# A change to a kernel

A Trainium2 kernel in raw Bass. Each change is traced through the code before it is run; then its result is given, and at the end why.

## The inputs

From the reference program:

~~~python
D_MODEL = 1024
BATCH = 1
SEQ = 256
DEPTH = 2
GRID_W = 64
CTX_LEN = 256
EPS = 1e-6
ROPE_THETA = 10000.0
Q_BLOCK = 128
FOURIER_WIDTH = D_MODEL // 4
FOURIER_GROUPS = 4
FOURIER_GROUP_DIM = FOURIER_WIDTH // FOURIER_GROUPS
DIFF_WIDTH = D_MODEL - FOURIER_WIDTH
DIFF_HEAD_DIM = 64
DIFF_V_DIM = 2 * DIFF_HEAD_DIM
DIFF_HEADS = DIFF_WIDTH // DIFF_V_DIM
IN_WIDTH_EVEN = 3 * DIFF_WIDTH + FOURIER_WIDTH
ATTN_SCALE = DIFF_HEAD_DIM ** -0.5
LAMBDA_STD = 0.1
CONV_WIDTH = 31
D_FF = -(-8 * D_MODEL // (3 * 256)) * 256
N_A_LAYERS = DEPTH // 2
N_B_LAYERS = DEPTH - N_A_LAYERS
D_RNN = D_MODEL
RG_HEADS = 4
RG_BLOCK = D_RNN // RG_HEADS
CONV_W = 4
RG_C = 8.0
HEAD_DIM = 128
N_HEADS = D_MODEL // HEAD_DIM
D_ATT = N_HEADS * HEAD_DIM
MOBA_BLOCK = 256
MOBA_TOPK = 3
Q_CHUNK = 16
NEG_INF = -1e30
_drawn_inputs = setup_inputs
def setup_inputs(seed=0):
    out = dict(first_inputs(seed))
    for name, value in second_inputs(seed + 1).items():
        if name != "x":
            out[name + "_2"] = value
    return out
def setup_inputs(seed=0):
    import zlib
    import numpy as np
    out = dict(_drawn_inputs(seed))
    spreads = {}
    factors = {'ev_lambda_q2': 8.0,
     'od_pw1_b': 8.0,
     'od_dw_b': 6.042,
     'od_ln_g': 3.55,
     'od_ln_b': 7.726,
     'od_pw2_b': 5.187,
     'norm_g_2': 5.685,
     'rg_conv_b_2': 7.574,
     'rg_b_a_2': 8.0,
     'rg_b_x_2': 8.0,
     'kv_norm_g_2': 8.0,
     'kv_mod_b_2': 8.0,
     'final_norm_g_2': 2.795}
    for name, (base, spread) in spreads.items():
        noise = np.random.default_rng([zlib.crc32(name.encode()), seed]).standard_normal(out[name].shape)
        drawn = base * np.exp(spread * noise) if base else spread * noise
        out[name] = jnp.asarray(drawn.astype(out[name].dtype))
    for name, factor in factors.items():
        out[name] = (out[name] * factor).astype(out[name].dtype)
    return out
~~~

## The kernel

This version passes the check below. Parts that the changes do not touch are left out, as marked.

~~~python
from contextlib import ExitStack
import concourse.bass as bass
from concourse import mybir
F32 = mybir.dt.float32
R32 = mybir.dt.float32r
BF16 = mybir.dt.bfloat16
ALU = mybir.AluOpType
ACT = mybir.ActivationFunctionType
AX_X = mybir.AxisListType.X
P = 128
D = 1024
KT = D // P
S = 256
# ... lines 14 to 19 left out
SUB_SCALE = 1.0 - 0.2
# ... lines 21 to 23 left out
RG_CONV = 4
# ... lines 25 to 30 left out
ADA0 = 8
# ... lines 32 to 53 left out
COL = {}
# ... lines 55 to 57 left out
        COL[_name] = _g * P + _r
# ... lines 59 to 86 left out
def build(nc, t_in, out):
    with ExitStack() as ctx:
        sems = {}
        def sem(name):
            if name not in sems:
                sems[name] = ctx.enter_context(nc.semaphore(name))
            return sems[name]
# ... lines 94 to 96 left out
        def place(name, shape, offset, dtype=F32):
            return nc.alloc_sbuf_tensor_at(name, shape, dtype, offset=ARENA + offset)
        KB = 1024
# ... lines 100 to 104 left out
        BIG = 116 * KB
# ... lines 106 to 109 left out
        xn = place("xn", [P, NT, D], S1)
# ... lines 111 to 121 left out
        ident = small("ident", [P, P])
        ones = small("ones", [P, P])
        pcol = small("pcol", [P, 5 * P])
        mcol = small("mcol", [P, 20 * KT])
        mcol_ctx = small("mcol_ctx", [P, 2 * KT])
        silu_c = small("silu_c", [P, 3, KT])
        four_g = small("four_g", [P, 2, 2, P])
        rope = small("rope", [P, NT, 2, 32])
# ... lines 130 to 136 left out
        lam_tmp = small("lam_tmp", [P, 8])
        mx = small("mx", [P, 2, 2])
        nb = small("nb", [P, 2, 2])
        esum = small("esum", [P, 2, 2])
        rsum = small("rsum", [P, 2, 2])
        sp_c = small("sp_c", [P, 8, KT])
# ... lines 143 to 149 stand in the diff
        ctxT_hi = place("ctxT_hi", [P, KT, S], BIG + 32 * KB, R32)
        ctxT_lo = place("ctxT_lo", [P, KT, S], BIG + 40 * KB, R32)
        qT = place("qT", [P, HEADS, S], BIG)
        kT = place("kT", [P, HEADS, KEYS], BIG + 6 * KB)
        v_tok = place("v_tok", [P, 4, DIFF_W], BIG + 18 * KB)
        f_tok = place("f_tok", [P, NT, S], BIG + 30 * KB)
        rope_cos = place("rope_cos", [P, 512], 196 * KB)
        rope_sin = place("rope_sin", [P, 512], 198 * KB)
        rot = place("rot", [P, 2, 512], S1)
# ... lines 159 to 184 left out
        RUP = S + RG_CONV - 1
# ... lines 186 to 206 left out
        bank = [ctx.enter_context(nc.psum_tensor(f"bank{i}", [P, 512], F32)) for i in range(8)]
# ... lines 208 to 214 left out
        def pc(name, k=0, n=1):
            return pcol[:, COL[name] + k:COL[name] + k + n]
# ... lines 217 to 220 left out
        def _(sp):
            def load_unit(u, parts, i=None):
                n = u + ADA0
                if n >= N_LAND:
                    if n - N_LAND < ADA0:
                        sp.wait_ge(sem("ada0_used"), n - N_LAND + 1)
                    else:
                        sp.wait_ge(s_lo, at(n - N_LAND - ADA0 + 1, i, 6))
                slot = n % N_LAND
                for view, src in parts(w_land[slot]):
                    sp.dma_start(view, src).then_inc(landed[slot], 16)
# ... lines 232 to 237 left out
            def cols_pair(wa, ca, wb, cb, j):
                def parts(land):
                    v = land[:, :].rearrange("p (k n) -> p k n", k=4)
                    return [(v[:, :, 256 * h:256 * h + 256], kview(w)[:, 4 * j:4 * j + 4, bass.ds(c, 256)])
                            for h, (w, c) in enumerate(((wa, ca), (wb, cb)))]
# ... lines 243 to 248 left out
            ada = t_in["ada_w"]
            w_in = t_in["ev_w_in"][0]
            def rows(name, src, n, g, r):
                sp.dma_start(prow[r:r + n, g, :], src).then_inc(sem(f"prow{g}"), 16)
            def as_rows(name):
                h = t_in[name]
# ... lines 255 to 259 left out
            def load_rows(g):
                r = 0
                for name, n in ROW_GROUPS[g]:
                    if name == "od_dw_w_a":
                        src = as_rows("od_dw_w")[0:n, :]
                    elif name == "od_dw_w_b":
                        src = as_rows("od_dw_w")[P:P + n, :]
                    elif name in ("mod_b_2_0", "mod_b_2_1"):
                        layer = int(name[-1])
                        src = as_rows("mod_b_2")[n * layer:n * layer + n, :]
                    else:
                        src = as_rows(name)
                    rows(name, src, n, g, r)
# ... lines 273 to 289 stand in the diff
                       lambda j: cols_half(w_in, 768, j), lambda j: cols_half(w_in, 1280, j),
                       lambda j: cols_half(w_in, 1792, j)]
            for c in range(5):
# ... lines 293 to 298 stand in the diff
                    for g in range(4):
                        r = 64 * (g % 2)
                        sp.dma_start(four_w[r:r + 64, g // 2, r:r + 64], t_in["ev_fourier_w"][0, g]).then_inc(sem("four_in"), 16)
            def load_dense(stage, w, n_cols):
                for c in range(n_cols // 512):
                    for j in range(2):
                        load_unit(BASE[stage] + 2 * c + j, cols_half(w, 512 * c, j))
            def load_ffn(layer, loops):
                w1, w3, w2 = (t_in[n][layer] for n in ("ffn_w1", "ffn_w3", "ffn_w2"))
# ... lines 308 to 311 left out
                for n in loops:
                    with sp.Fori(0, n) as i:
# ... lines 314 to 321 left out
            load_dense("out", t_in["ev_w_out"][0], D)
# ... lines 323 to 327 left out
            load_pairs("pw1", t_in["od_pw1_w"][0])
            load_dense("pw2", t_in["od_pw2_w"][0], D)
            load_ffn(1, (5,))
            load_dense("rg_in", t_in["rg_w_in_2"][0], 2 * D)
            load_dense("rg_out", t_in["rg_w_out_2"][0], D)
            load_dense("kv", t_in["w_kv_2"], 2 * D)
            load_dense("att_in", t_in["att_w_in_2"][0], 2 * D)
            load_dense("att_out", t_in["att_w_out_2"][0], D)
            for t in range(NT):
                sp.wait_ge(sem("result"), t + 1)
                sp.dma_start(out[0, t * P:(t + 1) * P, :], xn[:, t, :]).then_inc(sem("stored"), 16)
# ... lines 339 to 344 stand in the diff
            pool.wait_ge(sem("ones"), 2)
            def pow_half(stage, n):
                pool.wait_ge(*seen("ms", stage, 1))
                pool.tensor_tensor(rstd[:, 0:n], ms[:, 0:n], neg_half[:, 0:n], ALU.pow).then_inc(sem("rstd"), 1)
            def pow_tiles(stage):
# ... lines 350 to 359 left out
            ada = [t_in["ada_w"][n] for n in range(2)]
            mod = [t_in["mod_w_2"][n] for n in range(2)]
            pow_half("n_x", NT)
            pow_half("n_ctx", NT)
            for q in range(3):
                load_job(q, ada[0], (q + 2) * D, range(2))
                if q == 2:
                    pool.wait_ge(sem("rot"), 16)
                    pool.dma_start(dft[:, :, :], t_in["k_dft"].rearrange("(t p) n -> p t n", p=P)).then_inc(sem("dft_in"), 16)
                load_job(q, ada[0], (q + 2) * D, range(2, 4))
            load_job(3, ada[0], 5 * D, range(2))
            pool.wait_ge(sem("rot"), 16)
            pool.dma_start(mask[:, :], t_in["k_mask"]).then_inc(sem("mask_in"), 16)
# ... lines 373 to 389 left out
            for n in range(2 * NT):
                t, cols = n // 2, slice(512 * (n % 2), 512 * (n % 2) + 512)
                pool.tensor_tensor(x[:, t, cols], x[:, t, cols], bias_gate[:, cols], ALU.add).then_inc(sem("x_bias"), 1)
# ... lines 393 to 406 left out
            for n, name in enumerate(("rg_w_a_2", "rg_w_x_2")):
                pool.wait_ge(s_step, 8 * 16 - 2 + 2 * n)
                pool.dma_start(rg_w[n][:, :, :, :], t_in[name][0].rearrange("h (k p) j -> p h k j", p=P)).then_inc(sem(f"rg_w{n}"), 16)
# ... lines 410 to 422 left out
        def _(act):
            def split_hi(u, i=None):
                if u >= UNITS:
                    return
                n = u + ADA0
# ... lines 428 to 430 left out
                act.activation(w_hi[u % N_SPLIT][:, :], w_land[n % N_LAND][:, :], ACT.Copy).then_inc(s_hi, 1)
            def norm_square(stage, src, junk):
                for t in range(NT):
                    act.activation(junk[:, t, :], src[:, t, :], ACT.Square,
# ... lines 435 to 443 left out
            def full_hi(stage, full, hi, ks=range(KT)):
                for n, k in enumerate(ks):
                    act.wait_ge(*seen("full", stage, n + 1))
                    act.activation(hi[:, k, :], full[:, k, :], ACT.Copy).then_inc(sem("hi"), 1)
            def tile_hi(stage, full, hi, unit, residual_steps=None):
                for n in range(NT * KT):
# ... lines 450 to 455 left out
                    act.activation(hi[:, k, t * P:t * P + P], full[:, k, t * P:t * P + P], ACT.Copy).then_inc(sem("hi"), 1)
            def gate_copy(stage, dst=None, b=4):
                dst = gate if dst is None else dst
                act.wait_ge(*seen("gmm", stage, 1))
                for h in range(2):
                    act.activation(dst[:, 512 * h:512 * h + 512], bank[b + h][:, :], ACT.Copy).then_inc(sem("gate"), 1)
# ... lines 462 to 478 stand in the diff
                n = turned[0]
                turned[0] += 1
                act.wait_ge(sem("turn"), n + 1)
                act.activation(dst[:, h0:h0 + nh, tok:tok + P],
                               bank[(4, 6)[n % 2]][:, 0:nh * P].rearrange("p (h s) -> p h s", h=nh),
                               ACT.Copy).then_inc(sem("turn_out"), 1)
            def turns(c):
                if c in (0, 1):
                    for t in range(NT):
                        turn_copy(qT, 4 * c, 4 - 2 * c, t * P)
                if c in (2, 3):
                    for src in range(2):
# ... lines 491 to 496 stand in the diff
                    act.wait_ge(*seen("rstd", "n_x", 1))
                    norm_square("n_ctx", ctx_x, ctx_junk)
                if c == 1:
                    act.wait_ge(sem("four_gmm"), 1)
                    act.activation(four_g[:, :, :, :].rearrange("p c f n -> p (c f n)"), bank[2][:, :], ACT.Copy).then_inc(sem("four_gs"), 1)
# ... lines 502 to 510 left out
                if c == 2:
                    act.wait_ge(s_used, 6)
                    for t in range(NT):
                        act.activation(k_ctx[:, t, :], bank[2 + t][:, :], ACT.Copy).then_inc(sem("in_act"), 1)
                if c == 3:
                    act.wait_ge(s_used, 8)
                    act.wait_ge(sem("turn"), 8)
                    for t in range(NT):
                        act.activation(k_ctx[:, t, 0:256], bank[2 + t][:, 0:256], ACT.Copy).then_inc(sem("in_act"), 1)
                        act.activation(v_tok[:, t, 0:256], bank[2 + t][:, 256:512], ACT.Copy).then_inc(sem("in_act"), 1)
                if c == 4:
                    for src, tile in ((0, NT), (1, 0)):
                        act.wait_ge(*((sem("in_lat"), 3) if src == 0 else (s_used, 10)))
                        for t in range(NT):
                            act.activation(v_tok[:, tile + t, 256:768], bank[2 * src + t][:, :], ACT.Copy).then_inc(sem("in_act"), 1)
            for f in range(2):
                act.wait_ge(sem("four_ft"), f + 1)
                act.activation(ftT[:, f, :], bank[4 + f][:, :], ACT.Copy).then_inc(sem("four_fts"), 1)
            ITS = [(h, t) for h in range(HEADS) for t in range(NT)]
            def exps(n):
                for c in range(2):
# ... lines 532 to 534 left out
                    act.activation(prob[:, n % 2, c, :], bank[2 * (n % 2) + c][:, :], ACT.Exp, scale=0.125,
                                   bias=nb[:, n % 2, c:c + 1], accum_out=esum[:, n % 2, c:c + 1]).then_inc(sem("d_exp"), 1)
            def head_out(n):
                h, t = ITS[n]
                act.wait_ge(sem("d_pv"), n + 1)
                act.activation(o_tok[:, t, h * P:h * P + P], bank[6 + n % 2][:, 0:P], ACT.Copy,
                               scale=rsum[:, n % 2, 0:1]).then_inc(sem("d_o"), 1)
            exps(0)
            act.wait_ge(sem("four_y"), 1)
            for f in range(2):
                act.activation(xT_hi[:, HEADS + f, :], bank[6][:, 256 * f:256 * f + 256], ACT.Copy).then_inc(sem("four_hi"), 1)
            for n in range(len(ITS)):
# ... lines 547 to 551 left out
                act.activation(diffT[:, n % 2, :, :].rearrange("p k s -> p (k s)"), bank[4 + n % 2][:, :], ACT.Copy).then_inc(sem("d_diffT"), 1)
# ... lines 553 to 570 left out
            def ffn(layer, loops):
# ... lines 572 to 574 left out
                def silu(c, u, i=None):
                    act.wait_ge(s_used, at(u + 2, i, 6))
                    for t in range(NT):
                        act.activation(silu_g[:, t, :], bank[t][:, 0:256], ACT.Silu).then_inc(sem("silu_g"), 1)
                def hidden_hi(c, i=None):
                    act.wait_ge(sem("h_turn"), at(off + c + 1, i, 2))
                    act.activation(hT_hi[:, :, :].rearrange("p k s -> p (k s)"), bank[6][:, :], ACT.Copy).then_inc(sem("hT_hi"), 1)
# ... lines 582 to 604 left out
            def rows_out(stage, dst, chunks):
                for c in chunks:
# ... lines 607 to 612 left out
                    for t in range(NT):
                        act.activation(dst[:, t, :], bank[2 * (c % 2) + t][:, :], ACT.Copy).then_inc(sem(f"{stage}_tok"), 1)
                    yield c
            tile_hi("n_pw1", xfull, xT_hi, BASE["pw1"] + 2, 4)
            for c in rows_out("pw1", ag_tok, range(4)):
# ... lines 618 to 620 left out
                for e in range(2):
                    act.activation(sig[:, e, :], bank[5][:, 256 * e:256 * e + 256], ACT.Sigmoid,
                                   bias=pc("od_pw1_b", KT + 2 * c + e)).then_inc(sem("pw1_sig"), 1)
                if c >= 1:
                    act.wait_ge(sem("conv_pe"), c)
                for e in range(2):
                    for n in range(PE_TAPS):
                        w = COL["od_dw_w_a"] + (CONV - PE_TAPS + n) * KT + 2 * c + e
                        act.activation(tap_diag[e][:, n, :], ident[:, :], ACT.Copy, scale=pcol[:, w:w + 1]).then_inc(sem("tap_diag"), 1)
# ... lines 630 to 632 left out
            for k in range(KT):
                act.wait_ge(sem("ln_norm"), k + 1)
                act.activation(xfull[:, k, :], csq[:, k, :], ACT.Silu, scale=pc("od_ln_g", k),
                               bias=pc("od_ln_b", k)).then_inc(sem("full"), 1)
                act.wait_ge(*seen("full", "ln", k + 1))
                act.activation(xT_hi[:, k, :], xfull[:, k, :], ACT.Copy).then_inc(sem("hi"), 1)
# ... lines 639 to 649 left out
            def rg_rows(c):
# ... lines 651 to 653 left out
                for t in range(NT):
                    act.activation(rg_tok[:, t, :], bank[2 * (c % 2) + t][:, :], ACT.Copy).then_inc(sem("rg_in_tok"), 1)
            def rg_turned(c, func=ACT.Copy):
                act.wait_ge(sem("rg_in_turn"), c + 1)
                for g in range(2):
                    k = 4 * (c % 2) + 2 * g
                    dst = ru_pad[:, k:k + 2, RG_CONV - 1:RUP] if c < 2 else gT[:, k:k + 2, :]
                    act.activation(dst, bank[4 + g][:, :].rearrange("p (k s) -> p k s", k=2), func).then_inc(sem("rg_turned"), 1)
            def rg_sigmoids(g):
                n, h = RG_GROUPS[g]
                act.wait_ge(sem("rg_gates"), g + 1)
                for e in range(2):
                    k = 2 * h + e
                    dst, b = ((r_gate, "rg_b_a_2"), (i_gate, "rg_b_x_2"))[n]
                    act.activation(dst[:, k, :], bank[6 + g % 2][:, 256 * e:256 * e + 256], ACT.Sigmoid,
                                   bias=pc(b, k)).then_inc(sem("rg_sig"), 1)
                if n == 0:
                    act.wait_ge(sem("rg_conv"), RG_CONV * 4 * (h // 2 + 1))
                    for k in (2 * h, 2 * h + 1):
                        act.wait_ge(sem("rg_sig"), rg_sigs(0, k))
                        act.activation(b_seq[:, k, :], r_gate[:, k, :], ACT.Tanh, scale=sp_c[:, 7, k:k + 1]).then_inc(sem("rg_th"), 1)
# ... lines 675 to 702 left out
            for k in range(0, 4, 2):
                act.activation(gT[:, k:k + 2, :], gT[:, k:k + 2, :], ACT.Silu).then_inc(sem("rg_g"), 1)
# ... lines 705 to 709 left out
            def copies(stage, c, dst):
# ... lines 711 to 714 left out
                for t in range(NT):
                    if c < 2:
                        if c == 1:
                            act.wait_ge(sem(f"{stage}_turn"), t + 1)
                        act.activation(a_tok[:, t, :], bank[2 * (c % 2) + t][:, :], ACT.Copy).then_inc(sem(f"{stage}_tok"), 1)
# ... lines 720 to 723 left out
            for stage, dst, turned_dst in (("kv", av, akT), ("att_in", ag, aqT)):
                if stage == "att_in":
                    full_hi("n_att", kv_full, xT_hi)
                for c in range(4 if stage == "kv" else 2):
                    copies(stage, c, dst)
                    if c < 2:
                        for t in range(NT):
                            n = 2 * c + t
                            act.wait_ge(sem(f"{stage}_turn"), n + 1)
                            act.activation(turned_dst[:, 4 * c:4 * c + 4, t * P:t * P + P],
                                           bank[4 + n % 2][:, :].rearrange("p (h s) -> p h s", h=4),
                                           ACT.Copy).then_inc(sem(f"{stage}_turned"), 1)
# ... lines 736 to 745 left out
            def gate_rows(c):
                act.wait_ge(s_used, base + 2 * c + 2)
                for t in range(NT):
                    act.activation(ag[:, t, 512 * (c - 2):512 * (c - 2) + 512], bank[t][:, :], ACT.Copy).then_inc(sem("att_in_rows"), 1)
            split_hi(base + 6)
            a_exp(0)
            for n, (h, t) in enumerate(A_ITS):
# ... lines 753 to 757 left out
                act.activation(apT[:, n % 2, 0:t + 1, :].rearrange("p k s -> p (k s)"),
                               bank[4 + n % 2][:, 0:(t + 1) * P], ACT.Copy).then_inc(sem("a_apT"), 1)
# ... lines 760 to 770 left out
            for c in range(2):
                for t in range(NT):
                    part = ag[:, t, 512 * c:512 * c + 512]
                    act.activation(part, part, ACT.Silu).then_inc(sem("ag_silu"), 1)
            for k in range(KT):
                act.wait_ge(*seen("tr", "ao", 4 * (k // 2) + 4))
                act.activation(xT_hi[:, k, :], bank[4 + k // 2][:, 256 * (k % 2):256 * (k % 2) + 256], ACT.Copy).then_inc(sem("hi"), 1)
# ... lines 778 to 780 left out
        def _(dve):
            count = [0]
            def link(ins):
                count[0] += 1
                ins.then_inc(sem("dve_chain"), 1)
                dve.wait_ge(sem("dve_chain"), count[0])
            def split_lo(u, i=None):
# ... lines 788 to 791 left out
                dve.tensor_tensor(w_lo[u % N_SPLIT][:, :], w_land[n % N_LAND][:, :],
                                  w_hi[u % N_SPLIT][:, :].bitcast(F32), ALU.subtract).then_inc(s_lo, 1)
# ... lines 794 to 809 left out
            def job_cols(q, i=None):
                v = JOBS[q]
                dve.wait_ge(s_red, at(q + 1, i, 1))
                if i is None:
                    dst, bias = mcol[:, v * KT:v * KT + KT], pcol[:, v * KT + (32 if v >= V_MOD0 else 0):][:, 0:KT]
                else:
                    dst = mcol[:, bass.ds(i * KT + v * KT, KT)]
                    bias = pcol[:, bass.ds(i * KT + (v * KT + (32 if v >= V_MOD0 else 0)), KT)]
                dve.tensor_tensor(dst, COLS[:, 0:KT], bias, ALU.add).then_inc(s_cols, 1)
            def norm_stats(stage, src, dst, n=NT, width=D):
                dve.wait_ge(*seen("ss", stage, n))
                dve.tensor_scalar(ms[:, 0:n], ss[:, 0:n], 1.0 / width, EPS, ALU.mult, ALU.add).then_inc(sem("ms"), 1)
                dve.wait_ge(*seen("rstd", stage, 1))
                if dst is not None:
                    for t in range(NT):
                        dve.tensor_scalar(dst[:, t, :], src[:, t, :], rstd[:, t:t + 1], None, ALU.mult).then_inc(sem("xn"), 1)
            def mod_cols(g, v_scale):
                link(dve.scalar_tensor_tensor(out=a_col[:, :], in0=mc(v_scale), scalar=1.0, in1=g, op0=ALU.add, op1=ALU.mult))
            def full_lo(stage, full, hi, lo, banks, a, b, ks=range(KT), turns=2 * KT, whole=False):
                if whole:
                    dve.wait_ge(*seen("tr", stage, turns))
                def low(n):
                    dve.wait_ge(*seen("hi", stage, n + 1))
                    dve.tensor_tensor(lo[:, ks[n], :], full[:, ks[n], :], hi[:, ks[n], :].bitcast(F32),
                                      ALU.subtract).then_inc(sem("lo"), 1)
                for n, k in enumerate(ks):
                    if not whole and k % 2 == 0:
                        dve.wait_ge(*seen("tr", stage, 2 * k + 4))
                    src = banks[k // 2][:, 256 * (k % 2):256 * (k % 2) + 256]
# ... lines 839 to 846 left out
            def gate_diag(stage, col, dst=None):
                g = (gate if dst is None else dst)[:, :].rearrange("p (k f) -> p k f", k=KT)
                dve.tensor_tensor(g, ident[:, :].unsqueeze(1).broadcast_to([P, KT, P]),
                                  col.unsqueeze(2).broadcast_to([P, KT, P]), ALU.mult).then_inc(sem("diag"), 1)
            parts_done = [0]
            def residual(c, t, b, wait):
# ... lines 853 to 856 left out
                link(dve.tensor_tensor(part, bank[b][:, :], gate[:, cols], ALU.mult))
                dve.tensor_tensor(x[:, t, cols], x[:, t, cols], part, ALU.add).then_inc(sem("xres"), 1)
            def tile_mean(stage, t, squares):
                dve.wait_ge(*seen("ss", stage, squares))
                mean_sq = ms[:, t:t + 1]
                if stage == "n_rg":
                    dve.tensor_scalar(mean_sq, ss[:, t:t + 1], 1.0 / D, EPS, ALU.mult, ALU.add).then_inc(sem("ms"), 1)
                else:
                    link(dve.tensor_tensor(mean_sq, ss[:, 2 * t:2 * t + 1], ss[:, 2 * t + 1:2 * t + 2], ALU.add))
                    dve.tensor_scalar(mean_sq, mean_sq, 1.0 / D, EPS, ALU.mult, ALU.add).then_inc(sem("ms"), 1)
            def tile_normed(stage, t):
                dve.wait_ge(*seen("rstd", stage, t + 1))
                dve.tensor_scalar(xn[:, t, :], x[:, t, :], rstd[:, t:t + 1], None, ALU.mult).then_inc(sem("xn"), 1)
            def tile_operand(stage, full, hi, lo, shift, banks, between, unit, squares=2 * NT):
                def low(n):
# ... lines 872 to 874 left out
                    dve.tensor_tensor(lo[:, k, cols], full[:, k, cols], hi[:, k, cols].bitcast(F32),
                                      ALU.subtract).then_inc(sem("lo"), 1)
                for n in range(NT * KT):
# ... lines 878 to 886 left out
                        split_lo(unit)
                    if n % 4 == 0:
                        dve.wait_ge(*seen("tr", stage, n + 4))
                    dve.tensor_scalar(full[:, k, t * P:t * P + P], bank[banks[t][k // 4]][:, P * (k % 4):P * (k % 4) + P],
                                      a_col[:, k:k + 1], mc(shift, k, 1), ALU.mult, ALU.add).then_inc(sem("full"), 1)
# ... lines 892 to 927 stand in the diff
                link(dve.tensor_tensor(sp_c[:, 3, :], sp_c[:, 1, :], sp_c[:, 4, :], ALU.mult))
                link(dve.tensor_tensor(sp_c[:, 4, :], sp_c[:, 3, :], sp_c[:, 3, :], ALU.mult))
                link(dve.tensor_scalar(sp_c[:, 5, :], sp_c[:, 4, :], 1.0 / 17, 1.0 / 15, ALU.mult, ALU.add))
                for n in range(13, 0, -2):
                    link(dve.tensor_tensor(sp_c[:, 5, :], sp_c[:, 5, :], sp_c[:, 4, :], ALU.mult))
                    link(dve.tensor_scalar(sp_c[:, 5, :], sp_c[:, 5, :], 1.0 / n, None, ALU.add))
                link(dve.tensor_tensor(sp_c[:, 5, :], sp_c[:, 5, :], sp_c[:, 3, :], ALU.mult))
                link(dve.scalar_tensor_tensor(out=sp_c[:, 5, :], in0=sp_c[:, 5, :], scalar=2.0, in1=sp_c[:, 2, :],
                                              op0=ALU.mult, op1=ALU.add))
                dve.tensor_scalar(sp_c[:, 7, :], sp_c[:, 5, :], -RG_C, None, ALU.mult).then_inc(sem("sp_done"), 1)
# ... lines 938 to 947 left out
            dve.wait_ge(sem("rope_in"), 16)
            def rotate(src, t, n):
                m = n // 64
                v = src[:, 0:n].rearrange("p (m h d) -> p m h d", m=m, h=2)
                c4 = rope_cos[:, 0:n].rearrange("p (m h d) -> p m h d", m=m, h=2)
                s4 = rope_sin[:, 0:n].rearrange("p (m h d) -> p m h d", m=m, h=2)
                v2 = src[:, 0:n].rearrange("p (m d) -> p m d", d=32)
                o4 = rot[:, t, 0:n].rearrange("p (m h d) -> p m h d", m=m, h=2)
                for dst, which in ((rope_cos, 0), (rope_sin, 1)):
                    ins = dve.tensor_tensor(dst[:, 0:n].rearrange("p (m d) -> p m d", d=32), v2,
                                            rope[:, t, which, :].unsqueeze(1).broadcast_to([P, 2 * m, 32]), ALU.mult)
                    link(ins)
                dve.tensor_tensor(o4[:, :, 0, :], c4[:, :, 0, :], s4[:, :, 1, :], ALU.subtract).then_inc(sem("rot"), 1)
                dve.tensor_tensor(o4[:, :, 1, :], s4[:, :, 0, :], c4[:, :, 1, :], ALU.add).then_inc(sem("rot"), 1)
            plan = [((s_used, 2), 0, 512, 0), ((s_used, 4), 2, 256, 2), ((sem("in_lat"), 1), 0, 512, 4),
                    ((sem("in_lat"), 2), 0, 256, 8)]
            def take(c):
# ... lines 965 to 968 left out
                for t in range(NT):
                    if c or t:
                        dve.wait_ge(sem("rot"), 4 * c + 2 * t)
                    rotate(bank[b + t], t, n)
                    if c == 1:
                        dve.tensor_copy(f_tok[:, t, :], bank[b + t][:, 256:512]).then_inc(sem("f_tok"), 1)
                    if c == 3:
                        dve.tensor_copy(v_tok[:, NT + t, 0:256], bank[b + t][:, 256:512]).then_inc(sem("v_lat"), 1)
# ... lines 977 to 982 stand in the diff
                    lambda k: mcol_ctx[:, k:k + 1], whole=True)
            split_lo(5)
            take(1)
            job_units(0, range(1))
            split_lo(6)
# ... lines 988 to 1006 left out
            for f in range(2):
                dve.wait_ge(sem("four_hi"), 2)
                dve.tensor_tensor(xT_lo[:, HEADS + f, :], bank[6][:, 256 * f:256 * f + 256],
                                  xT_hi[:, HEADS + f, :].bitcast(F32), ALU.subtract).then_inc(sem("four_lo"), 1)
            job_cols(2)
            def head_square(n):
# ... lines 1013 to 1017 left out
                dve.tensor_tensor_reduce(sq_junk[:, n % 2, :], o, o, 1.0, 0.0, ALU.mult, ALU.add,
                                         ss[:, t * HEADS + h:t * HEADS + h + 1]).then_inc(sem("ss"), 1)
            for n, (h, t) in enumerate(ITS):
# ... lines 1021 to 1030 left out
                dve.scalar_tensor_tensor(out=diff[:, b, :], in0=prob[:, b, 1, :], scalar=rsum[:, b, 1:2],
                                         in1=prob[:, b, 0, :], op0=ALU.mult, op1=ALU.add).then_inc(sem("d_diff"), 1)
# ... lines 1033 to 1037 left out
            for t in range(NT):
                o = o_tok[:, t, :].rearrange("p (h e) -> p h e", h=HEADS)
                dve.tensor_tensor(o, o, rstd[:, t * HEADS:t * HEADS + HEADS].unsqueeze(2).broadcast_to([P, HEADS, P]),
                                  ALU.mult).then_inc(sem("xn"), 1)
# ... lines 1042 to 1066 left out
            def ffn(layer, loops, first_job, left):
# ... lines 1068 to 1074 left out
                def hidden_lo(c, i=None):
                    dve.wait_ge(sem("hT_hi"), at(off + c + 1, i, 2))
                    dve.tensor_tensor(hT_lo[:, :, :].rearrange("p k s -> p (k s)"), bank[6][:, :],
                                      hT_hi[:, :, :].rearrange("p k s -> p (k s)").bitcast(F32),
                                      ALU.subtract).then_inc(sem("hT_lo"), 1)
# ... lines 1080 to 1133 left out
            def conv_taps(c):
                dve.wait_ge(sem("pw1_glu"), 2 * c + 2)
                for tap in range(CONV - PE_TAPS):
                    for k in (2 * c, 2 * c + 1):
                        src = u_pad[:, k, tap:tap + S]
# ... lines 1139 to 1147 left out
            def conv_whole(c):
                dve.wait_ge(sem("conv_pe"), c + 1)
                for k in (2 * c, 2 * c + 1):
                    dve.wait_ge(sem("conv"), last_step[k])
                    dve.tensor_tensor(conv[:, k, :], conv[:, k, :], bank[6][:, 256 * (k % 2):256 * (k % 2) + 256],
                                      ALU.add).then_inc(sem("conv_whole"), 1)
# ... lines 1154 to 1213 left out
            for c in range(2):
# ... lines 1215 to 1221 left out
                for tap in range(RG_CONV):
                    w = COL["rg_conv_w_2"] + tap * KT
                    for e in range(4):
                        k = 4 * c + e
                        src = ru_pad[:, k, tap:tap + S]
# ... lines 1227 to 1236 left out
            for k in range(KT):
# ... lines 1238 to 1242 left out
                dve.scalar_tensor_tensor(out=b_seq[:, k, :], in0=y_full[:, k, :], scalar=1.0, in1=b_seq[:, k, :],
                                         op0=ALU.add, op1=ALU.mult).then_inc(sem("rg_m"), 1)
# ... lines 1245 to 1252 left out
            def rg_low(k):
                dve.wait_ge(*seen("hi", "rg", k + 1))
                dve.tensor_tensor(xT_lo[:, k, :], y_full[:, k, :], xT_hi[:, k, :].bitcast(F32),
                                  ALU.subtract).then_inc(sem("lo"), 1)
# ... lines 1257 to 1322 left out
            for k in range(KT):
                dve.wait_ge(*seen("hi", "ao", k + 1))
                dve.tensor_tensor(xT_lo[:, k, :], bank[4 + k // 2][:, 256 * (k % 2):256 * (k % 2) + 256],
                                  xT_hi[:, k, :].bitcast(F32), ALU.subtract).then_inc(sem("lo"), 1)
# ... lines 1327 to 1332 left out
            for t in range(NT):
                if t == 1:
                    tile_normed("n_last", 1)
                dve.wait_ge(*seen("xn", "n_last", t + 1))
                dve.tensor_tensor(xn[:, t, :], xn[:, t, :], last_gate[:, :], ALU.mult).then_inc(sem("result"), 1)
        @block.tensor
        def _(pe):
# ... lines 1340 to 1345 left out
            def half(u, j, hi, lo, banks, last=None, ready=None, ts=range(NT), ks=range(4), part=False):
                wh = w_hi[u % N_SPLIT][:, :].rearrange("p (k n) -> p k n", k=4)
                wl = w_lo[u % N_SPLIT][:, :].rearrange("p (k n) -> p k n", k=4)
                for t in ts:
                    for k in ks:
# ... lines 1351 to 1354 left out
                        kt = 4 * j + k
# ... lines 1356 to 1362 left out
            def turn_norm(stage, src, banks):
                pe.wait_ge(*seen("xn", stage, NT))
                for k in range(KT):
                    for t in range(NT):
                        pe.transpose(banks[k // 2][:, 256 * (k % 2) + t * P:256 * (k % 2) + t * P + P],
                                     src[:, t, k * P:k * P + P], ident[:, :]).then_inc(sem("tr"), 1)
            def turn_tile(stage, t, banks):
                pe.wait_ge(*seen("xn", stage, t + 1))
                for k in range(KT):
                    pe.transpose(bank[banks[t][k // 4]][:, P * (k % 4):P * (k % 4) + P],
                                 xn[:, t, k * P:k * P + P], ident[:, :]).then_inc(sem("tr"), 1)
            def first_chunk(stage, u, banks, turned=False):
                if not turned:
# ... lines 1376 to 1382 left out
            def gate_mm(stage, src=None, b=4):
                src = gate if src is None else src
                pe.wait_ge(*seen("diag", stage, 1))
                for h in range(2):
                    ins = pe.matmul(bank[b + h][:, :], ones[:, :], src[:, 512 * h:512 * h + 512], start=True, stop=True)
# ... lines 1388 to 1396 left out
            def job_reduce(q, i=None):
                pe.wait_ge(s_step, at(8 * q + 8, i, 8))
                if q >= 1:
                    pe.wait_ge(s_cols, at(q, i, 1))
                for k in range(KT):
                    ins = pe.matmul(COLS[:, k:k + 1], job_sum[:, k * P:k * P + P], ones[:, 0:1], start=True, stop=True)
# ... lines 1403 to 1434 stand in the diff
                for src in range(1 if c < 2 else 2):
                    for t in range(NT):
                        n = turned[0]
                        turned[0] += 1
                        if src == 0:
                            pe.wait_ge(sem("rot"), rot_need - 2 * (1 - t))
                        else:
                            pe.wait_ge(sem("in_act"), {2: t + 1, 3: 2 + 2 * t + 1}[c])
                        if n >= 2:
                            pe.wait_ge(sem("turn_out"), n - 1)
                        buf = rot if src == 0 else k_ctx
                        for h in range(nh):
# ... lines 1447 to 1453 stand in the diff
                for side, (event, b) in enumerate(events[c]):
                    for name, n in bank_read[event]:
                        pe.wait_ge(sem(name), n)
                    for j in range(2):
                        u = 2 * c + j
# ... lines 1459 to 1464 left out
                        ins = half(u, j, hi, lo, bank[b:b + 2], last, "n_x" if c == 0 else None)
                    if last is None:
                        ins.then_inc(sem("in_lat"), 1)
                    if c == 1:
                        pe.wait_ge(*seen("full", "n_ctx", KT))
                    if c >= 1 and side == 0:
                        turn_heads(c - 1)
# ... lines 1472 to 1478 stand in the diff
                                            start=True, stop=True)
                    ins.then_inc(sem("four_gmm"), 1)
                    turn_norm("n_ctx", ctx_x, bank[4:8])
                    pe.wait_ge(sem("four_gs"), 1)
            pe.wait_ge(sem("dft_in"), 16)
            pe.wait_ge(sem("f_tok"), 2)
            pe.wait_ge(sem("turn_out"), 12)
            for f in range(2):
                for t in range(NT):
                    ins = pe.matmul(bank[4 + f][:, :], f_tok[:, t, f * P:f * P + P], dft[:, t, :], start=t == 0, stop=t == NT - 1)
# ... lines 1489 to 1498 left out
            def turn_diff(n):
# ... lines 1500 to 1502 left out
                for k in range(4):
                    ins = pe.transpose(bank[4 + n % 2][:, k * P:k * P + P], diff[:, n % 2, k * P:k * P + P], ident[:, :])
# ... lines 1505 to 1536 left out
            pe.wait_ge(*seen("xn", "sub", NT))
            for h in range(HEADS):
                for t in range(NT):
                    pe.transpose(bank[2 + h // 2][:, 256 * (h % 2) + t * P:256 * (h % 2) + t * P + P],
                                 o_tok[:, t, h * P:h * P + P], ident[:, :]).then_inc(sem("tr"), 1)
# ... lines 1542 to 1808 left out
def constants():
    import numpy as np
    ident = np.eye(P, dtype=np.float32)
# ... lines 1812 to 1816 left out
    rope = np.stack([np.cos(ang), np.sin(ang)], axis=1).astype(np.float32)
# ... lines 1818 to 1843 left out
~~~

## The check

Each version is built for the chip and then run in the instruction-level simulator with its race detector on. The run must end, and the outputs must be finite and agree with the reference within bounds. A version can fail by a data race, a semaphore race, a deadlock, NaN or inf, wrong values, a read of memory that it has not written, or a refusal by the build. The simulator fills memory that was never written with NaN and refuses most reads of bytes that still belong to an earlier tile.

## Change 1, to the kernel above

~~~diff
--- before.py
+++ after.py
@@ -143,7 +143,9 @@
         prow = place("prow", [P, 5, P], 112 * KB)
         ctx_x = place("ctx_x", [P, NT, D], BIG)
         ctx_full = place("ctx_full", [P, KT, S], BIG)
-        ada_rows = place("ada_rows", [2, 2 * D], BIG + 8 * KB)
+        ada_rows = place("ada_rows", [P, 2, 512], BIG + 8 * KB)
+        silu_pad = place("silu_pad", [P, KT, 32], BIG + 12 * KB)
+        ada_sel = place("ada_sel", [P, 4], BIG + 13 * KB)
         ctx_junk = place("ctx_junk", [P, NT, D], BIG + 18 * KB)
         lam_in = place("lam_in", [P, 4, 64], BIG + 16 * KB)
         lam_junk = place("lam_junk", [P, 2, 64], BIG + 17 * KB)
@@ -273,17 +275,12 @@
                     r += n
             sp.dma_start(ident[:, :], t_in["k_ident"]).then_inc(sem("ident_in"), 16)
             load_rows(0)
-            sp.dma_start(x[:, :, :], t_in["x"][0].rearrange("(t p) d -> p t d", p=P)).then_inc(sem("x_in"), 16)
             for n in range(4):
                 load_unit(n - ADA0, rows_pair(ada[0], n * 256))
-            load_rows(1)
+            sp.dma_start(x[:, :, :], t_in["x"][0].rearrange("(t p) d -> p t d", p=P)).then_inc(sem("x_in"), 16)
             for n in range(4, 6):
                 load_unit(n - ADA0, rows_pair(ada[0], (n - 4) * 256, D))
-            for g in (2, 3, 4):
-                load_rows(g)
-            sp.dma_start(rope[:, :, :, :], t_in["k_rope"].rearrange("(t p) c d -> p t c d", p=P)).then_inc(sem("rope_in"), 16)
-            for n, name in enumerate(("ev_lambda_q1", "ev_lambda_k1", "ev_lambda_q2", "ev_lambda_k2")):
-                sp.dma_start(lam_in[:, n, :], t_in[name][0:1, :].broadcast_to([P, 64])).then_inc(sem("lam_in"), 16)
+            load_rows(1)
             for n in range(6, ADA0):
                 load_unit(n - ADA0, rows_pair(ada[0], (n - 4) * 256, D))
             in_cols = [lambda j: cols_half(w_in, 0, j), lambda j: cols_pair(w_in, 512, w_in, 3 * DIFF_W, j),
@@ -293,6 +290,11 @@
                 for j in range(2):
                     load_unit(2 * c + j, in_cols[c](j))
                 if c == 0:
+                    for g in (2, 3, 4):
+                        load_rows(g)
+                    sp.dma_start(rope[:, :, :, :], t_in["k_rope"].rearrange("(t p) c d -> p t c d", p=P)).then_inc(sem("rope_in"), 16)
+                    for n, name in enumerate(("ev_lambda_q1", "ev_lambda_k1", "ev_lambda_q2", "ev_lambda_k2")):
+                        sp.dma_start(lam_in[:, n, :], t_in[name][0:1, :].broadcast_to([P, 64])).then_inc(sem("lam_in"), 16)
                     sp.dma_start(ctx_x[:, :, :], t_in["ctx"][0].rearrange("(t p) d -> p t d", p=P)).then_inc(sem("ctx_in"), 16)
                     sp.dma_start(four_c[:, :, :], t_in["k_dft64"].rearrange("c p n -> p c n")).then_inc(sem("four_in"), 16)
                     sp.wait_ge(sem("four_zero"), 1)
@@ -339,6 +341,7 @@
             sp.wait_ge(sem("stored"), 16 * NT)
         @block.gpsimd
         def _(pool):
+            pool.memset(silu_pad[:, :, :], 0.0).then_inc(sem("silu_zero"), 1)
             pool.memset(ones[:, :], 1.0).then_inc(sem("ones"), 1)
             pool.memset(neg_half[:, :], -0.5).then_inc(sem("ones"), 1)
             pool.memset(four_w[:, :, :], 0.0).then_inc(sem("four_zero"), 1)
@@ -462,17 +465,17 @@
             act.wait_ge(sem("cols_in"), 1)
             act.activation(silu_c[:, :, :], pcol[:, COL["c"]:COL["c"] + 24].rearrange("p (c k) -> p c k", c=3),
                            ACT.Silu).then_inc(sem("silu_c"), 1)
+            act.wait_ge(sem("silu_zero"), 1)
+            act.activation(silu_pad[:, :, 0:2], pcol[:, COL["c"]:COL["c"] + 16].rearrange("p (c k) -> p k c", c=2),
+                           ACT.Silu).then_inc(sem("silu_pad"), 1)
             act.wait_ge(sem("x_in"), 16)
             norm_square("n_x", x, xn)
             split_hi(0)
             split_hi(1)
+            act.wait_ge(sem("ada0_used"), ADA0 // 2)
+            act.activation(ada_rows[:, 0, :], bank[0][:, :], ACT.Copy).then_inc(sem("ada0_rows"), 1)
             act.wait_ge(sem("ada0_used"), ADA0)
-            for n in range(4):
-                act.activation(ada_rows[:, 512 * n:512 * n + 512], bank[n][0:2, :], ACT.Copy).then_inc(sem("ada0_rows"), 1)
-            act.wait_ge(sem("lam_dot"), 2)
-            act.activation(lam_tmp[:, 2:4], lam_tmp[:, 0:2], ACT.Exp).then_inc(sem("lam_exp"), 1)
-            act.wait_ge(sem("sp_abs"), 1)
-            act.activation(sp_c[:, 1, :], sp_c[:, 0, :], ACT.Exp, scale=-1.0).then_inc(sem("sp_exp"), 1)
+            act.activation(ada_rows[:, 1, 256:512], bank[1][:, 256:512], ACT.Copy).then_inc(sem("ada0_rows"), 1)
             full_hi("n_x", xfull, xT_hi)
             turned = [0]
             def turn_copy(dst, h0, nh, tok):
@@ -491,6 +494,11 @@
                         for t in range(NT):
                             turn_copy(kT, 4 * (c - 2), 4 - 2 * (c - 2), (S if src == 0 else 0) + t * P)
             for c in range(5):
+                if c == 2:
+                    act.wait_ge(sem("lam_dot"), 2)
+                    act.activation(lam_tmp[:, 2:4], lam_tmp[:, 0:2], ACT.Exp).then_inc(sem("lam_exp"), 1)
+                    act.wait_ge(sem("sp_abs"), 1)
+                    act.activation(sp_c[:, 1, :], sp_c[:, 0, :], ACT.Exp, scale=-1.0).then_inc(sem("sp_exp"), 1)
                 split_hi(2 * c + 2)
                 if c == 0:
                     act.wait_ge(sem("ctx_in"), 16)
@@ -892,36 +900,49 @@
                     if k >= 1:
                         low(n - 1)
                 low(NT * KT - 1)
-            for g in range(5):
+            def rows_turned(g, src):
                 dve.wait_ge(sem("prow_tr"), g + 1)
                 n = sum(k for _, k in ROW_GROUPS[g])
-                dve.tensor_copy(pcol[:, g * P:g * P + n], bank[4 + g % 4][:, 0:n]).then_inc(sem("cols_in"), 1)
-                if g == 0:
-                    norm_stats("n_x", x, xn)
+                dve.tensor_copy(pcol[:, g * P:g * P + n], src[:, 0:n]).then_inc(sem("cols_in"), 1)
+            dve.wait_ge(sem("ident_in"), 16)
+            by_group = ident[:, :].rearrange("p (e h m) -> p e h m", e=2, h=2)
+            dve.tensor_tensor(ada_sel[:, :].rearrange("p (h c) -> p h c", h=2), by_group[:, 0, :, 0:2], by_group[:, 1, :, 0:2],
+                              ALU.add).then_inc(sem("ada_sel"), 1)
+            rows_turned(0, bank[4])
+            norm_stats("n_x", x, xn)
+            rows_turned(1, bank[5])
             split_lo(0)
             split_lo(1)
-            dve.wait_ge(sem("lam_in"), 64)
-            dve.wait_ge(sem("cols_in"), 5)
-            for n in range(2):
-                dve.tensor_tensor_reduce(lam_junk[:, n, :], lam_in[:, 2 * n, :], lam_in[:, 2 * n + 1, :], 1.0, 0.0,
-                                         ALU.mult, ALU.add, lam_tmp[:, n:n + 1]).then_inc(sem("lam_dot"), 1)
-            lam = pc("rg_lambda_2", 0, KT)
-            link(dve.tensor_scalar(sp_c[:, 2, :], lam, -1.0, 0.0, ALU.mult, ALU.max))
-            dve.scalar_tensor_tensor(out=sp_c[:, 0, :], in0=sp_c[:, 2, :], scalar=2.0, in1=lam,
-                                     op0=ALU.mult, op1=ALU.add).then_inc(sem("sp_abs"), 1)
-            dve.wait_ge(sem("lam_exp"), 1)
-            link(dve.tensor_tensor(lam_tmp[:, 4:5], lam_tmp[:, 3:4], lam_tmp[:, 2:3], ALU.subtract))
-            link(dve.tensor_scalar(lam_tmp[:, 5:6], lam_tmp[:, 4:5], -(1.0 - SUB_SCALE), None, ALU.add))
-            dve.wait_ge(sem("ada0_tr"), 16)
-            turned = bank[0][:, 0:32].rearrange("p (v c) -> p v c", c=2)
-            dve.tensor_tensor(mcol[:, 0:2 * KT], turned[:, :, 0], pcol[:, 0:2 * KT], ALU.add).then_inc(sem("ada0_cols"), 1)
-            dve.tensor_tensor(mcol_ctx[:, :], turned[:, :, 1], pcol[:, 0:2 * KT], ALU.add).then_inc(sem("ada0_cols"), 1)
+            dve.wait_ge(sem("ada0_used"), ADA0)
+            dve.tensor_copy(ada_rows[:, 1, 0:256], bank[1][:, 0:256]).then_inc(sem("ada0_rows1"), 1)
+            dve.wait_ge(sem("ada0_tr"), 8)
+            dve.wait_ge(sem("cols_in"), 2)
+            turned = bank[2][:, 0:32].rearrange("p (v b h c) -> p v h b c", v=2, b=4, h=2)
+            bias0 = pcol[:, 0:2 * KT].rearrange("p (v h b) -> p v h b", v=2, h=2)
+            for n, dst in enumerate((mcol[:, 0:2 * KT], mcol_ctx[:, :])):
+                dve.tensor_tensor(dst.rearrange("p (v h b) -> p v h b", v=2, h=2), turned[:, :, :, :, n], bias0,
+                                  ALU.add).then_inc(sem("ada0_cols"), 1)
             dve.wait_ge(sem("ada0_cols"), 2)
             mod_cols(pc("mix_norm_g", 0, KT), 1)
             link(dve.scalar_tensor_tensor(out=b_col[:, :], in0=mcol_ctx[:, KT:2 * KT], scalar=1.0,
                                           in1=pc("mix_norm_g", 0, KT), op0=ALU.add, op1=ALU.mult))
             full_lo("n_x", xfull, xT_hi, xT_lo, bank[4:8], lambda k: a_col[:, k:k + 1], lambda k: mc(0, k, 1))
+            def lambda_dots():
+                for g in range(2, 5):
+                    rows_turned(g, bank[3][:, P * (g - 2):P * (g - 1)])
+                dve.wait_ge(sem("lam_in"), 64)
+                for n in range(2):
+                    dve.tensor_tensor_reduce(lam_junk[:, n, :], lam_in[:, 2 * n, :], lam_in[:, 2 * n + 1, :], 1.0, 0.0,
+                                             ALU.mult, ALU.add, lam_tmp[:, n:n + 1]).then_inc(sem("lam_dot"), 1)
+                dve.wait_ge(sem("cols_in"), 5)
+                lam = pc("rg_lambda_2", 0, KT)
+                link(dve.tensor_scalar(sp_c[:, 2, :], lam, -1.0, 0.0, ALU.mult, ALU.max))
+                dve.scalar_tensor_tensor(out=sp_c[:, 0, :], in0=sp_c[:, 2, :], scalar=2.0, in1=lam,
+                                         op0=ALU.mult, op1=ALU.add).then_inc(sem("sp_abs"), 1)
             def softplus_lambda():
+                dve.wait_ge(sem("lam_exp"), 1)
+                link(dve.tensor_tensor(lam_tmp[:, 4:5], lam_tmp[:, 3:4], lam_tmp[:, 2:3], ALU.subtract))
+                link(dve.tensor_scalar(lam_tmp[:, 5:6], lam_tmp[:, 4:5], -(1.0 - SUB_SCALE), None, ALU.add))
                 dve.wait_ge(sem("sp_exp"), 1)
                 link(dve.tensor_scalar(sp_c[:, 3, :], sp_c[:, 1, :], 2.0, None, ALU.add))
                 link(dve.reciprocal(sp_c[:, 4, :], sp_c[:, 3, :]))
@@ -977,6 +998,7 @@
             split_lo(2)
             norm_stats("n_ctx", ctx_x, ctx_x)
             split_lo(3)
+            lambda_dots()
             take(0)
             split_lo(4)
             full_lo("n_ctx", ctx_full, ctxT_hi, ctxT_lo, bank[4:8], lambda k: b_col[:, k:k + 1],
@@ -1403,32 +1425,35 @@
                 ins.then_inc(s_red, 1)
             pe.wait_ge(sem("ident_in"), 16)
             pe.wait_ge(sem("ones"), 2)
-            def turn_rows(g):
+            def turn_rows(g, dst):
                 pe.wait_ge(sem(f"prow{g}"), 16 * len(ROW_GROUPS[g]))
                 n = sum(k for _, k in ROW_GROUPS[g])
-                if g == 4:
-                    pe.wait_ge(sem("cols_in"), 1)
-                pe.transpose(bank[4 + g % 4][:, 0:n], prow[0:n, g, :], ident[0:n, 0:n]).then_inc(sem("prow_tr"), 1)
-            turn_rows(0)
-            pe.wait_ge(sem("silu_c"), 1)
+                pe.transpose(dst[:, 0:n], prow[0:n, g, :], ident[0:n, 0:n]).then_inc(sem("prow_tr"), 1)
+            turn_rows(0, bank[4])
+            def ada0_sums(v):
+                for b in range(4):
+                    pe.matmul(bank[2][:, 16 * v + 4 * b:16 * v + 4 * b + 4], ada_rows[:, v, b * P:b * P + P], ada_sel[:, :],
+                              start=True, stop=True).then_inc(sem("ada0_tr"), 1)
+            pe.wait_ge(sem("silu_pad"), 1)
             for n in range(ADA0):
                 pe.wait_ge(landed[n % N_LAND], 32 * (n // N_LAND + 1))
                 w = w_land[n % N_LAND][:, :].rearrange("p (k n) -> p k n", k=2)
                 for e in range(2):
-                    kt = 2 * (n % 4) + e
                     for h in range(2):
-                        ins = pe.matmul(bank[2 * (n // 4) + h][0:2, :], silu_c[:, 0:2, kt],
-                                        w[:, e, 512 * h:512 * h + 512], start=kt == 0, stop=kt == KT - 1)
+                        r = 32 * (2 * e + h)
+                        ins = pe.matmul(bank[n // 4][r:r + 32, :], silu_pad[:, 2 * (n % 4) + e, :],
+                                        w[:, e, 512 * h:512 * h + 512], start=n % 4 == 0, stop=n % 4 == 3)
                 ins.then_inc(sem("ada0_used"), 1)
                 if n == 5:
-                    for g in range(1, 5):
-                        turn_rows(g)
-                if n == 6:
-                    pe.wait_ge(sem("cols_in"), 5)
+                    turn_rows(1, bank[5])
+                    pe.wait_ge(sem("cols_in"), 2)
                     turn_norm("n_x", xn, bank[4:8])
-            pe.wait_ge(sem("ada0_rows"), 4)
-            for n in range(2 * KT):
-                pe.transpose(bank[0][:, 2 * n:2 * n + 2], ada_rows[0:2, n * P:n * P + P], ident[0:2, 0:2]).then_inc(sem("ada0_tr"), 1)
+            pe.wait_ge(sem("ada_sel"), 1)
+            pe.wait_ge(sem("ada0_rows"), 1)
+            ada0_sums(0)
+            pe.wait_ge(sem("ada0_rows"), 2)
+            pe.wait_ge(sem("ada0_rows1"), 1)
+            ada0_sums(1)
             def turn_heads(c):
                 nh = 4 if c % 2 == 0 else 2
                 rot_need = {0: 4, 1: 8, 2: 12, 3: 16}[c]
@@ -1447,7 +1472,7 @@
                             ins = pe.transpose(bank[(4, 6)[n % 2]][:, h * P:h * P + P], buf[:, t, h * P:h * P + P], ident[:, :])
                         ins.then_inc(sem("turn"), 1)
             turned = [0]
-            bank_read = [[("ada0_cols", 2)], [], [("rot", 4)], [("rot", 8), ("f_tok", 2)], [("rot", 12)],
+            bank_read = [[("ada0_rows", 2), ("ada0_rows1", 1)], [("cols_in", 5)], [("rot", 4)], [("rot", 8), ("f_tok", 2)], [("rot", 12)],
                          [("in_act", 2)], [("rot", 16), ("v_lat", 2)], [("in_act", 6)]]
             events = [[(0, 0)], [(1, 2)], [(2, 0), (3, 2)], [(4, 0), (5, 2)], [(6, 0), (7, 2)]]
             for c in range(5):
@@ -1472,7 +1497,10 @@
                     if c >= 3 and side == 0:
                         job_reduce(c - 3)
                 if c == 0:
+                    for g in (2, 3, 4):
+                        turn_rows(g, bank[3][:, P * (g - 2):P * (g - 1)])
                     pe.wait_ge(sem("four_in"), 16 * 5)
+                    pe.wait_ge(sem("ada0_cols"), 2)
                     for m in range(2):
                         for f in range(2):
                             ins = pe.matmul(bank[2][:, 256 * m + P * f:256 * m + P * f + P], four_c[:, m, :], four_w[:, f, :],
~~~

### Trace

1. Hunks in order.
 - Placement: `ada_rows` becomes [P,2,512] (BIG+8 KB to +12 KB). New: `silu_pad` [P,8,32] (1024 B at BIG+12 KB) and `ada_sel` [P,4] (BIG+13 KB).
 - SP: `x` loads after four ada units, and row group 1 after six. Groups 2 to 4, `rope` and `lam_in` move behind units 0 and 1.
 - Pool: memset of `silu_pad`, semaphore `silu_zero`.
 - ACT: fills `silu_pad`; copies bank 0 and half of bank 1 to `ada_rows`; the lambda and softplus Exps move to c == 2.
 - DVE: `rows_turned`, `ada_sel`, the other half of bank 1, a new reading of `turned` from bank 2, `lambda_dots`; the lambda tail goes into `softplus_lambda`.
 - PE: four 32-row outputs per bank, `ada0_sums` into bank 2, groups 2 to 4 into bank 3; `bank_read[0]` and `[1]` change.

2. Space. The old `ada_rows` took 2*1024*4 = 8 KB, BIG+8 to +16 KB; the three new tiles end at BIG+13 KB+16 B, inside it. `ctx_x` ends at BIG+8 KB and `lam_in` starts at BIG+16 KB. `kT` spans BIG+6 to +18 KB and covers the three new tiles and `lam_in`. ACT writes it only in `turns(2)` and `turns(3)`, after transposes that PE issues behind `ada0_sums`. Is `lam_in` still being read by then? ACT passes `act.wait_ge(sem("lam_dot"), 2)` at c == 2, and both dots finish before that.

3. `silu_pad`. Pool zeroes all 32 columns, ACT waits `silu_zero` 1 and writes `[:, :, 0:2]` from 16 pcol columns viewed as [P,8,2]; PE waits `silu_pad` 1. Both writers precede the read, and columns 2 to 31 are zeros, not NaN.

4. The products. At n=0, e=0, h=0: r=0, lhsT is `silu_pad[:, 0, :]` (128x32), the output is bank 0 rows 0 to 31, start true. At e=1, h=1: r=96. At n=3: kt 6 and 7, stop true. n=4 starts bank 1; n=7 closes it. Does start in one quadrant erase another? The Trainium skill's PSUM page puts the zero region at bank times written quadrant, so four groups in four quadrants are independent. Its TensorE page admits output starts 0/32/64/96, so r=96 is legal there. All 128 rows of each bank get written.

5. The selection. `ident` columns split as 64e+32h+m; `ada_sel` column 2h+c has ones at p = 32h+c and p = 64+32h+c, exactly the rows r+c for e=0 and e=1. `ada0_sums(v)` writes bank 2 columns 16v+4b+2h+c. The view "(v b h c) -> v h b c" reads that; the destination index 8v+4h+b names feature 512h+128b, which is the old order. Operands have three free dimensions and only one input is PSUM. Values agree with the old sum up to rounding order.

6. Ordering over banks 0 to 2. ACT copies bank 0 at `ada0_used` 4 while PE writes bank 1. PE reads `ada_rows` after `ada0_rows` 1, then 2 and `ada0_rows1` 1; DVE reads bank 2 after `ada0_tr` 8 (two calls of four). Chunk 0 rewrites banks 0 and 1 after `("ada0_rows", 2), ("ada0_rows1", 1)`. The four-gmm rewrites bank 2 after `ada0_cols` 2. These orders hold.

7. Is there a bank conflict? After `ada0_used` 8, ACT reads `bank[1][:, 256:512]` and DVE reads `bank[1][:, 0:256]`, with nothing between them. The skill's PSUM page counts a ScalarE read beside a VectorE read of one bank and quadrant as a collision, even at disjoint columns. Whether this check reports it is a separate question. In the accepted "ao" stage, ACT reads bank 4 columns 256:512 for k=1, and DVE, released by `seen("hi", "ao", k + 1)`, reads bank 4 columns 0:256; no printed wait separates those reads. That version passed, so two reads are evidently not reported. No writer shares the interval. A chip hazard remains, and a weak suspicion here.

8. Rows. Group 0 goes to bank 4 and group 1 to bank 5; PE waits `cols_in` 2 before `turn_norm` overwrites banks 4 to 7. Groups 2 to 4 take bank 3 columns 0, 128 and 256, at most 384 of 512. Bank 3 has no earlier user, and `bank_read[1]` waits `cols_in` 5 before chunk 1 writes it. `pc("mix_norm_g")` is now read after `cols_in` 2 rather than 5; the group table is left out, so its group cannot be confirmed.

9. Deadlock at the early stall. PE at n=5 waits `cols_in` 2 and xn. DVE needs group 0, then `ss` and `rstd`, then `prow_tr` 2, which PE issued before waiting. ACT reaches `norm_square` on `silu_zero` and `x_in`, and SP issues `x` before unit 4. SP's `load_rows(1)` stands after two units that have no slot wait. No cycle.

10. Deadlock at `lambda_dots`. DVE waits `prow_tr` 5, issued by PE after chunk 0. Chunk 0 needs `split_lo(0)`, `split_lo(1)` and the n_x operand, all earlier on DVE. The loads for groups 2 to 4 and `lam_in` follow only units 0 and 1. ACT waits for `lam_dot` only at c == 2; `take(0)` and the n_ctx operand come later on DVE but need nothing from c == 2. DVE's `split_lo(6)` needs ACT's c == 2 split, whose lambda inputs are ready by then.

11. Removed waits. PE no longer waits `silu_c`; the next wait, `silu_pad`, is raised by the next ACT instruction, and ACT is strict FIFO. DVE's `lam_exp` wait moves with its readers into `softplus_lambda`. That function's call site is left out, so whether it precedes the attention's use of `lam_tmp[:, 5:6]` is not visible. The other tenants of prow's bytes at 112 KB are not printed either.

12. Weighing. No printed line yields a certain failure: shapes, selection, bank reuse and waits close. The riskiest new access is the double read of bank 1. Its bank reuse closes on `bank_read[0]`, and the accepted "ao" pattern suggests the detector tolerates the read pair. The unseen call site and an output at partition 96 are lesser risks. The version should pass.

Verdict before the run: it passes the check (chance of passing: 71 in 100).

### Result

The version failed with a data race.

~~~text
PsumBankConflict: PSUM bank conflict (core 0): DVE READ(bank1) and the earlier Activation READ(bank1) both use PSUM bank 1, partitions 0-31, and nothing orders them: the earlier instruction is Activation instruction #8 and engine DVE is only synchronized with Activation instructions through #6.
Prior Instruction I-855 : ACT Activation wait:S[ada0_used]>=8 out=[dt.float32@ada_rows_94_set+768:[[1024, 128], [1, 256]]] in=[dt.float32@bank1_set+256:[[512, 128], [1, 256]], 0, 1, 0] func=ActivationFunctionType.Copy  update:S[ada0_rows]++1
Current Instruction I-2206 : DVE TensorCopy wait:S[ada0_used]>=8 out=[dt.float32@ada_rows_94_set+512:[[1024, 128], [1, 256]]] in=[dt.float32@bank1_set:[[512, 128], [1, 256]]]  update:S[ada0_rows1]++1
~~~

## Trying a fix

Step 7 found it: I-855 and I-2206 read bank1, partitions 0-31; DVE knows Activation only through #6, not #8. One engine must read bank 1: DVE, leaving bank 0 to ACT. `rows_turned(2)` similarly reads bank 3 during PE's later transposes, so `lambda_dots` needs `prow_tr` 5 first.

~~~diff
--- before.py
+++ after.py
@@ -475,6 +475,4 @@
             act.wait_ge(sem("ada0_used"), ADA0 // 2)
             act.activation(ada_rows[:, 0, :], bank[0][:, :], ACT.Copy).then_inc(sem("ada0_rows"), 1)
-            act.wait_ge(sem("ada0_used"), ADA0)
-            act.activation(ada_rows[:, 1, 256:512], bank[1][:, 256:512], ACT.Copy).then_inc(sem("ada0_rows"), 1)
             full_hi("n_x", xfull, xT_hi)
             turned = [0]
@@ -915,5 +913,5 @@
             split_lo(1)
             dve.wait_ge(sem("ada0_used"), ADA0)
-            dve.tensor_copy(ada_rows[:, 1, 0:256], bank[1][:, 0:256]).then_inc(sem("ada0_rows1"), 1)
+            dve.tensor_copy(ada_rows[:, 1, :], bank[1][:, :]).then_inc(sem("ada0_rows1"), 1)
             dve.wait_ge(sem("ada0_tr"), 8)
             dve.wait_ge(sem("cols_in"), 2)
@@ -929,4 +927,5 @@
             full_lo("n_x", xfull, xT_hi, xT_lo, bank[4:8], lambda k: a_col[:, k:k + 1], lambda k: mc(0, k, 1))
             def lambda_dots():
+                dve.wait_ge(sem("prow_tr"), 5)
                 for g in range(2, 5):
                     rows_turned(g, bank[3][:, P * (g - 2):P * (g - 1)])
@@ -1452,5 +1451,4 @@
             pe.wait_ge(sem("ada0_rows"), 1)
             ada0_sums(0)
-            pe.wait_ge(sem("ada0_rows"), 2)
             pe.wait_ge(sem("ada0_rows1"), 1)
             ada0_sums(1)
@@ -1473,5 +1471,5 @@
                         ins.then_inc(sem("turn"), 1)
             turned = [0]
-            bank_read = [[("ada0_rows", 2), ("ada0_rows1", 1)], [("cols_in", 5)], [("rot", 4)], [("rot", 8), ("f_tok", 2)], [("rot", 12)],
+            bank_read = [[("ada0_rows", 1), ("ada0_rows1", 1)], [("cols_in", 5)], [("rot", 4)], [("rot", 8), ("f_tok", 2)], [("rot", 12)],
                          [("in_act", 2)], [("rot", 16), ("v_lat", 2)], [("in_act", 6)]]
             events = [[(0, 0)], [(1, 2)], [(2, 0), (3, 2)], [(4, 0), (5, 2)], [(6, 0), (7, 2)]]
~~~

Bank 1 now has one reader, and both PE waits match the single increments of `ada0_rows` and `ada0_rows1`. The bank 3 reads follow all three PE writes, and those transposes need nothing from `lambda_dots`, so the new wait closes no cycle. No bytes are added. What remains is unseen: other tenants of prow's bytes at 112 KB, the group of `mix_norm_g`, and the `softplus_lambda` call site. Passing is likelier than not. Chance of passing: 77 in 100.

The patched version passed the check.

The run confirms that the patched version passes; it was not run on a chip. The patch cures the bank 1 fault and gives up splitting that copy between ACT and DVE, and the overlap of the first bank 3 copy with later transposes. The `prow_tr` hunk was not tested alone. "One engine must read bank 1" is too strong: a wait between the reads would also do. "Bank 1 now has one reader" holds only for this stage.

## Why change 1 failed

The deciding rule is in the Trainium skill's PSUM page: two engines on one bank and quadrant at the same time collide, reads included, even at disjoint columns. The change has ACT read columns 256:512 of bank 1 and DVE read columns 0:256, each behind `ada0_used` 8, and nothing orders the two reads. Before the change ACT alone copied banks 0 to 3 into `ada_rows`, and row groups 0 to 3 had a bank each.

The same rule covers PE writes beside a DVE read of bank 3.

A chip can be harmed: where the two reads overlap, the PSUM page gives `PSUM_COLLISION`, status 1004, and mostly wrong data for the readers. How far they overlap in time was not run.

The trace in hindsight. Step 7 named the exact pair and the right rule, then dropped them: "That version passed, so two reads are evidently not reported." That was inferred from the "ao" loops without showing that those reads are truly unordered or ever overlap; why they were not reported there is not settled. The printed `four_hi` code pointed the other way: DVE waits `sem("four_hi")` 2 before either read of bank 6, so both ACT reads are finished first. "No writer shares the interval" is true but beside the rule.

Step 8 passed a second fault. With `prow_tr` awaited at `g + 1`, DVE could copy group 2 out of bank 3 while PE transposed group 3 into the same bank; the disjoint columns do not help. The patched version does not have it, since `lambda_dots` first waits `prow_tr` 5. No message reports that pair, so a stop on it was not run. Step 12's "bank reuse and waits close" falls with both, and its "suggests the detector tolerates the read pair" repeats step 7's false inference.

To carry over. When a PSUM evacuation is split between ScalarE and VectorE, or several results are packed into one bank, look for an order between every two engines' accesses to that bank and quadrant, reads against reads and disjoint columns included. A shared wait on the producer does not order the consumers with each other.
